# A change to a kernel

A Trainium2 kernel in raw Bass. Each change is traced through the code before it is run; then its result is given, and at the end why.

## The inputs

From the reference program:

~~~python
D_MODEL = 1024
BATCH = 1
SEQ = 512
DEPTH = 1
DEC_BATCH = 1
DEC_SEQ = 1024
PAST_LEN = 128
D_RWKV = 512
RWKV_HEAD = 64
RWKV_HEADS = D_RWKV // RWKV_HEAD
W_LORA = 32
A_LORA = 32
G_LORA = 96
GN_EPS = 64e-5
C_CONV = 512
CONV_W = 31
LN_EPS = 1e-5
N_BRANCHES = 2
N_EXPERTS = 16
D_FF_EXPERT = 1024
CAPACITY_FACTOR = 2
RMS_EPS = 1e-6
RWKV_COLS = 3 * D_RWKV + 2 * W_LORA + 2 * A_LORA + G_LORA
IN_COLS = RWKV_COLS + 2 * C_CONV + N_BRANCHES * D_MODEL
kernel_name = "hybrid_rwkv7_conformer_ec_moe_encoder"
_drawn_inputs = setup_inputs
def setup_inputs(seed: int = 0) -> dict:
    key = jax.random.key(seed)
    ks = jax.random.split(key, 32)
    L, D, E, F = DEPTH, D_MODEL, N_EXPERTS, D_FF_EXPERT
    f32 = jnp.float32
    nrm = lambda k, shape, s: jax.random.normal(k, shape, f32) * s
    return {
        "x_prompt": nrm(ks[0], (BATCH, SEQ, D), 1.0),
        "x_sample": nrm(ks[1], (DEC_BATCH, DEC_SEQ, D), 1.0),
        "norm_mix": 1.0 + nrm(ks[2], (L, D), 0.05),
        "w_in": nrm(ks[3], (L, D, IN_COLS), D ** -0.5),
        "shift_mu_prev": jax.random.uniform(ks[4], (L, RWKV_COLS), f32, 0.0, 0.5),
        "shift_mu_next": jax.random.uniform(ks[5], (L, RWKV_COLS), f32, 0.0, 0.5),
        "decay_w0": jax.random.uniform(ks[6], (L, 2, D_RWKV), f32, -5.0, -1.0),
        "decay_up": nrm(ks[7], (L, 2, W_LORA, D_RWKV), 0.1),
        "iclr_a0": nrm(ks[8], (L, 2, D_RWKV), 0.1),
        "iclr_up": nrm(ks[9], (L, 2, A_LORA, D_RWKV), 0.1),
        "gate_up": nrm(ks[10], (L, G_LORA, D_RWKV), G_LORA ** -0.5),
        "k_k": 0.85 + nrm(ks[11], (L, D_RWKV), 0.05),
        "k_a": 1.0 + nrm(ks[12], (L, D_RWKV), 0.05),
        "r_k": nrm(ks[13], (L, RWKV_HEADS, RWKV_HEAD), 0.1),
        "lnx_w": 1.0 + nrm(ks[14], (L, D_RWKV), 0.05),
        "lnx_b": nrm(ks[15], (L, D_RWKV), 0.02),
        "w_o_rwkv": nrm(ks[16], (L, D_RWKV, D), D_RWKV ** -0.5),
        "dw_kernel": nrm(ks[17], (L, CONV_W, C_CONV), CONV_W ** -0.5),
        "dw_bias": nrm(ks[18], (L, C_CONV), 0.02),
        "conv_ln_w": 1.0 + nrm(ks[19], (L, C_CONV), 0.05),
        "conv_ln_b": nrm(ks[20], (L, C_CONV), 0.02),
        "w_o_conv": nrm(ks[21], (L, C_CONV, D), C_CONV ** -0.5),
        "w_out": nrm(ks[22], (L, D, D), D ** -0.5),
        "norm_ffn": 1.0 + nrm(ks[23], (L, D), 0.05),
        "router_w": nrm(ks[24], (L, D, E), D ** -0.5),
        "router_b": nrm(ks[25], (L, E), 0.01),
        "exp_w_gate": nrm(ks[26], (L, E, D, F), D ** -0.5),
        "exp_w_up": nrm(ks[27], (L, E, D, F), D ** -0.5),
        "exp_w_down": nrm(ks[28], (L, E, F, D), F ** -0.5),
        "norm_final": 1.0 + nrm(ks[29], (D,), 0.05),
    }
def setup_inputs(seed=0):
    import zlib
    import numpy as np
    out = dict(_drawn_inputs(seed))
    spreads = {}
    factors = {'decay_up': 4.592,
     'iclr_a0': 3.725,
     'k_k': 3.644,
     'k_a': 2.898,
     'lnx_w': 3.434,
     'lnx_b': 7.835,
     'dw_bias': 4.051,
     'conv_ln_b': 5.72,
     'router_b': 25.484,
     'conv_ln_w': 3.485,
     'norm_ffn': 2.703}
    for name, (base, spread) in spreads.items():
        noise = np.random.default_rng([zlib.crc32(name.encode()), seed]).standard_normal(out[name].shape)
        drawn = base * np.exp(spread * noise) if base else spread * noise
        out[name] = __import__('jax').numpy.asarray(drawn.astype(out[name].dtype))
    for name, factor in factors.items():
        out[name] = (out[name] * factor).astype(out[name].dtype)
    return out
~~~

## The kernel

This version passes the check below. Parts that the changes do not touch are left out, as marked.

~~~python
import numpy as np
import concourse.bass as bass
from concourse import mybir
from contextlib import ExitStack
F32 = mybir.dt.float32
U32 = mybir.dt.uint32
F32R = mybir.dt.float32r
ALU = mybir.AluOpType
ACT = mybir.ActivationFunctionType
AXIS = mybir.AxisListType
P = 128
D = 1024
KD = D // P
T_PROMPT, T_SAMPLE = 512, 1024
T = T_PROMPT + T_SAMPLE
BLK = 512
NB = T // BLK
DR = 512
HEADS, HD = 8, 64
# ... lines 20 to 23 left out
CC = 512
CT = CC // P
TAPS = 31
PAD = TAPS // 2
E = 16
FF = 1024
CAP = [2 * T_PROMPT // E, 2 * T_SAMPLE // E]
# ... lines 31 to 35 left out
N_CONV, N_GATE, N_TILES = 2 * CT, 2 * KD, 38
# ... lines 37 to 41 left out
for _name, _n in (("norm_mix", KD), ("norm_ffn", KD), ("mu_prev", 14), ("mu_next", 14), ("k_k", HP), ("k_a", HP), ("r_k", HP),
                  ("decay_w0", 2 * HP), ("iclr_a0", 2 * HP), ("dw_bias", CT), ("conv_ln_w", CT), ("conv_ln_b", CT),
                  ("dw_kernel", CT * TAPS)):
# ... lines 45 to 61 left out
    def put(name, value, at=0):
# ... lines 63 to 71 left out
        after = t[:, None] > t[None, :] if d == 0 else t[:, None] < t[None, :]
# ... lines 73 to 113 left out
def allocate(nc, ctx, g):
# ... lines 115 to 119 left out
    def con(name, at=0, n=None, rows=slice(0, P)):
# ... lines 121 to 127 left out
    g.conv_dram = nc.dram_tensor("conv_dram", (P, CT, T), F32).ap()
# ... lines 129 to 148 left out
    for hp, at in enumerate(GROUP_AT):
# ... lines 150 to 156 left out
def small_units():
    units = {}
    for s in range(N_TILES):
# ... lines 160 to 162 left out
        if last is not None:
            for n in range(3):
                units[s, 4 + n] = ("turn", last, n)
            if last % 2 == 1:
                units[s, 7] = ("bonus", last // 2, 0)
# ... lines 168 to 172 left out
def taps_at(s):
    for i, at in enumerate(GROUP_AT):
        n = s - at - 5
        if 0 <= n:
            first = [0, 3, 7, 11, 15, 19, 23, 27, 31] if i < CT - 1 else [0, 3, 7, 11, 15, 20, 26, 31]
            if n + 1 < len(first):
                return [(i, tap) for tap in range(first[n], first[n + 1])]
# ... lines 180 to 195 left out
    at = i % 2 if d == 0 else 1 - i % 2
# ... lines 197 to 218 left out
    e.masks, at = place(WORK_KEY, [P, N_CON_ALL - N_CON])
# ... lines 220 to 222 left out
    e.decay, at = place(at, [HD, 2, NCH, HP, 2])
# ... lines 224 to 226 left out
    e.GB, at = several(at, [P, BASE, BASE], 2)
    e.XB, at = several(at, [P, BASE, 2, BASE], 2)
    (e.outer, e.outer_v), at = several(at, [P, BASE, BASE], 2)
# ... lines 230 to 234 left out
    at = WORK_CIN
# ... lines 236 to 239 left out
    at = WORK_CONV
# ... lines 241 to 243 left out
def scan_front(nc, a, g):
# ... lines 245 to 255 left out
    def mk(name, at=0, n=None):
# ... lines 257 to 290 left out
    def products(pe, d, j, first, second):
# ... lines 292 to 294 left out
        for hp in L4:
            for r in ROWS:
                if d == 0:
                    nc.tensor.matmul(bank[first][r, hp * P:(hp + 1) * P], KB[d][u][r, hp, 1, c],
                                     AR[d][u][r, hp, :, c], start=True, stop=True)
                else:
                    nc.tensor.matmul(bank[first][r, hp * P:hp * P + CH], KB[d][u][r, hp, 1, c],
# ... lines 302 to 328 left out
        for x, n, count, name, at in (((G_, 0, 2, "mask_a", 0), (M_, 1, 1, "mask_b", 0)) if d == 0 else
                                      ((RB_, 0, 1, "mask_a", 3 * HD), (M_, 1, 2, "mask_b", 2 * HD))):
# ... lines 331 to 335 left out
    def masked_c(dve, d, j, pair):
        dve.wait_ge(e.m_c[1], j + 1)
        lo = pair[0]
        src = banks[HD:P, lo:lo + 2, d * HP * CH:(d + 1) * HP * CH]
# ... lines 340 to 355 left out
        tt = nc.vector.tensor_tensor
# ... lines 357 to 370 left out
def project(nc, a, g, block, e):
    with ExitStack() as ctx:
# ... lines 373 to 417 left out
        m_rate, m_keys, m_values, m_bonus, m_turn = (
            sem(f"p_m_{n}") for n in ("rate", "keys", "values", "bonus", "turn"))
        a_rate, a_exp, a_square, a_norm, a_bonus, a_stage = (
            sem(f"p_a_{n}") for n in ("rate", "exp", "square", "norm", "bonus", "stage"))
# ... lines 422 to 427 left out
        span = lambda t, lo=0, hi=T: g.banks[:, 3 * (t % 2) * BLK + lo:3 * (t % 2) * BLK + hi]
# ... lines 429 to 450 left out
        def emptied(u):
# ... lines 452 to 454 left out
            if kind == "bonus":
# ... lines 456 to 549 left out
        def _(pe):
# ... lines 551 to 564 left out
            def first(t, b, k):
# ... lines 566 to 595 left out
            def bonus(q, out):
# ... lines 597 to 611 left out
            def values(hp, b, out):
                pe.wait_ge(shifted, 3 * hp + 4)
                for n in range(4):
                    lo = b * BLK + n * P
                    mm = nc.tensor.transpose(out[:, n * P:(n + 1) * P], val[:, lo:lo + P], g.c("ident"))
                mm.then_inc(m_values, 1)
            def unit(u):
# ... lines 619 to 624 left out
                elif kind == "bonus":
                    bonus(n, out)
# ... lines 627 to 635 left out
            for b in range(NB):
                for t in range(2):
                    if b == 0:
                        pe.wait_ge(w_split, t + 1)
                    for k in range(KD):
                        if t == 0:
                            split_in(b, k)
                        mm = first(t, b, k)
# ... lines 644 to 724 left out
        def _(act):
# ... lines 726 to 728 left out
            def high(t):
                act.wait_ge(w_in, 16 * (t + 1))
                if t >= 2:
                    act.wait_ge(projected, t - 1)
                nc.scalar.activation(w_high[t % 2][:], w[:], ACT.Copy).then_inc(w_high_done, 1)
# ... lines 734 to 742 left out
            def h_top(b, lo, hi):
                for n in range(lo, hi):
# ... lines 745 to 749 left out
            high(0)
# ... lines 751 to 754 left out
            high(1)
# ... lines 756 to 772 left out
            def merge_gate(t, n):
                act.wait_ge(projected, t + 1)
                act.wait_ge(gate_out, 16 * n)
                act.wait_ge(cin_done, min(n // 3 + 1, CT))
# ... lines 777 to 828 left out
            def bonus(q):
                hp, b = divmod(q, NB)
                act.wait_ge(m_bonus, q + 1)
                nc.scalar.activation(g.bonus[:, 4 * b:4 * b + 4, 2 * hp:2 * hp + 2],
                                     unit_bank(number["bonus", q, 0])[:, 0:8].rearrange("p (n h) -> p n h", h=2),
# ... lines 834 to 861 left out
            for s in range(1, N_TILES + 1):
# ... lines 863 to 869 left out
                if s + 1 < N_TILES:
                    high(s + 1)
# ... lines 872 to 884 left out
                if last is not None:
                    stage(("turn", last, 1))
                    stage(("turn", last, 2))
                    if last % 2 == 1:
                        bonus(last // 2)
# ... lines 890 to 895 left out
                if s == N_TILES - 1:
                    act.wait_ge(conv_out, 16 * CT)
# ... lines 898 to 901 left out
        def _(dve):
# ... lines 903 to 942 left out
            def convolve_in(t, i):
                dve.wait_ge(projected, t + 1)
                dve.wait_ge(gated_done, i + 1)
                for lo, hi, shift in ((0, T_PROMPT, PAD), (T_PROMPT, T, 2 * PAD)):
                    ins = tt(cin[:, lo + shift:hi + shift], span(t, lo, hi), gated[:, lo:hi], ALU.mult)
                ins.then_inc(cin_done, 1)
            def convolve(i, tap):
# ... lines 950 to 958 left out
                else:
                    dve.wait_ge(conv_out, 16 * i)
                    for lo, hi, shift in ((0, T_PROMPT, 0), (T_PROMPT, T, PAD)):
                        ins = stt(conv[:, lo:hi], cin[:, lo + shift + tap:hi + shift + tap], wt,
                                  acc[:, lo + shift:hi + shift], ALU.mult, ALU.add)
                    ins.then_inc(conv_done, 1)
                    dve.wait_ge(conv_done, i + 1)
            def shift(t, tile):
                out, n, at = dest(tile), tile - T_LORA, moved.index(tile)
                dve.wait_ge(own_done, at + 1)
                for lo, hi in GROUPS:
                    ch.count(stt(out[:, lo + 1:hi], span(t, lo, hi - 1), g.v("mu_prev", n), out[:, lo + 1:hi],
                                 ALU.mult, ALU.add))
                ch.wait()
                for lo, hi in GROUPS:
                    ins = stt(out[:, lo:hi - 1], span(t, lo + 1, hi), g.v("mu_next", n), out[:, lo:hi - 1],
# ... lines 975 to 1056 left out
            dve.wait_ge(conv_out, 16 * CT)
# ... lines 1058 to 1061 left out
MIX_ORDER = (1, 2, 0)
MIX_TILES = 2 * KD
QT = BLK // P
def scan(nc, a, g, block, e):
    with ExitStack() as ctx:
# ... lines 1067 to 1088 left out
        yb, vt, sq = in_fe(0, 0), in_fe(1, 0), in_fe(0, 1)
        small = sb("small", [P, 4, QT, HEADS])
        heads = lambda v: v.rearrange("p (h c) -> p h c", c=HD)
        each = lambda v: v.unsqueeze(2).to_broadcast([P, HEADS, HD])
        first_rows = lambda q: slice(MIX_ORDER[0] * BLK + q * P, MIX_ORDER[0] * BLK + (q + 1) * P)
        DONE_AT = MIX_ORDER[0] * BLK // CH + BLK // CH - 1
        c_in, c_added, c_sum, c_mean, c_rooted, c_normed = (
            sem(f"s_c_{n}") for n in ("in", "added", "sum", "mean", "rooted", "normed"))
        ln_in, f_centred, f_squared, f_summed, f_rooted, f_normed, f_extra, f_weighed, f_shifted = (
            sem(f"s_f_{n}") for n in ("ln_in", "centred", "squared", "summed", "rooted", "normed", "extra",
# ... lines 1099 to 1115 left out
        def landed(eng, sem4, d, i, each):
            eng.wait_ge(sem4[d][i % 2], each * (i // 2 + 1))
# ... lines 1118 to 1120 left out
        def _(sp):
# ... lines 1122 to 1180 left out
            def finished(i):
# ... lines 1182 to 1184 left out
                for q in range(QT):
                    if i == 0:
                        sp.wait_ge(c_normed, CT)
                        sp.dma_start(ya[q][:], g.y_dram[0, first_rows(q), :]).then_inc(ya_in, 16)
                    else:
# ... lines 1190 to 1194 left out
                        else:
                            sp.dma_start(vt[q], g.v_tok[first_rows(q), :]).then_inc(vt_in, 16)
            for i in range(NCH):
# ... lines 1198 to 1223 left out
                if i == 2:
                    sp.dma_start(cv[:], g.conv_dram[:, :, MIX_ORDER[0] * BLK:(MIX_ORDER[0] + 1) * BLK]).then_inc(c_in, 16)
# ... lines 1226 to 1460 left out
        def _(pool):
# ... lines 1462 to 1492 left out
            def shift(q):
                pool.wait_ge(f_extra, q + 1)
                tt(vt[q], vt[q], lnb[:], ALU.add).then_inc(f_shifted, 1)
# ... lines 1496 to 1525 left out
        def _(dve):
# ... lines 1527 to 1569 left out
            def conv(i):
# ... lines 1571 to 1575 left out
                if i == 6:
                    ch.wait()
                    for k in range(CT):
# ... lines 1579 to 1590 left out
                if i == 11:
                    dve.wait_ge(c_rooted, 2)
                    for k in range(CT):
# ... lines 1594 to 1602 left out
            def centre(q):
# ... lines 1604 to 1606 left out
                ch.link(nc.vector.tensor_reduce(small[:, 0, q, :], heads(ya[q][:]), AXIS.X, ALU.add))
                stt(heads(ya[q][:]), each(small[:, 0, q, :]), -1.0 / HD, heads(ya[q][:]), ALU.mult, ALU.add)\
                    .then_inc(f_centred, 1)
            def variance(q):
                dve.wait_ge(f_squared, q + 1)
                nc.vector.tensor_reduce(small[:, 1, q, :], heads(sq[q]), AXIS.X, ALU.add).then_inc(f_summed, 1)
            def extra(q):
                dve.wait_ge(vt_in, 16 * QT)
                tt(heads(vt[q]), heads(vt[q]), each(g.bonus[:, QT * MIX_ORDER[0] + q, :]), ALU.mult).then_inc(f_extra, 1)
            def normalise():
                dve.wait_ge(f_rooted, 1)
                ch.link(nc.vector.reciprocal(small[:, 3, :, :], small[:, 2, :, :]))
                for q in range(QT):
                    tt(heads(ya[q][:]), heads(ya[q][:]), each(small[:, 3, q, :]), ALU.mult).then_inc(f_normed, 1)
            def joined(q):
                dve.wait_ge(f_weighed, q + 1)
                dve.wait_ge(f_shifted, q + 1)
                tt(ya[q][:], ya[q][:], vt[q], ALU.add)
            def aside(i):
# ... lines 1626 to 1630 left out
                if i == 21:
                    for q in range(QT):
                        variance(q)
                    for q in range(QT):
                        extra(q)
# ... lines 1636 to 1688 left out
def mixing(nc, a, g):
    SLOTS = MIX_TILES * NB
    SEG = 2 * E
    with ExitStack() as ctx:
# ... lines 1693 to 1699 left out
        c_high, c_low = sb("x_c_high", [P, CT, BLK], F32R), sb("x_c_low", [P, CT, BLK], F32R)
# ... lines 1701 to 1705 left out
        sq = [sb(f"x_sq{i}", [P, BLK]) for i in range(CT)]
        ya, lnw, lnb = g.ya, g.lnw, g.lnb
        yb = [sb(f"x_yb{j}", [P, DR]) for j in range(2)]
        vt = [sb(f"x_vt{j}", [P, DR]) for j in range(QT)]
# ... lines 1710 to 1720 left out
        top, top_p = sb("x_top", [48, CAP[1]]), sb("x_top_p", [48, CAP[0]])
        place, place_p = sb("x_place", [48, CAP[1]], U32), sb("x_place_p", [48, CAP[0]], U32)
        first, first_p = sb("x_first", [48, CAP[1]]), sb("x_first_p", [48, 2 * CAP[0]])
        pick, pick_p = sb("x_pick", [48, CAP[1]]), sb("x_pick_p", [48, CAP[0]])
        diff, diff_p = sb("x_diff", [48, CAP[1]]), sb("x_diff_p", [48, CAP[0]])
        rest, rest_p = sb("x_rest", [48, CAP[1]]), sb("x_rest_p", [48, CAP[0]])
        w_in = [sem(f"x_w_in{j}") for j in range(2)]
        g_in, x0_in = [sem(f"x_g_in{j}") for j in range(3)], [sem(f"x_x0_in{j}") for j in range(3)]
        y_in, yb_in = [sem(f"x_y_in{j}") for j in range(QT)], [sem(f"x_yb_in{j}") for j in range(2)]
# ... lines 1730 to 1735 left out
        centred, squared, summed, rooted, normed, extra, done, gate, turned, y_high_done, y_split = (
            sem(f"x_{n}") for n in ("centred", "squared", "summed", "rooted", "normed", "extra", "done", "gate",
# ... lines 1738 to 1750 left out
        tok = lambda n: slice(MIX_ORDER[n] * BLK, (MIX_ORDER[n] + 1) * BLK)
        rows = lambda n, q: slice(MIX_ORDER[n] * BLK + q * P, MIX_ORDER[n] * BLK + (q + 1) * P)
        cols = lambda q: slice(q * P, (q + 1) * P)
        heads = lambda v: v[:].rearrange("p (h c) -> p h c", c=HD)
        each = lambda v: v.unsqueeze(2).to_broadcast([P, HEADS, HD])
# ... lines 1756 to 1764 left out
        later = lambda n, q: QT * (n - 1) + q
# ... lines 1766 to 1768 left out
        with nc.Block() as block:
            @block.sync
            def _(sp):
                def load_w(s):
                    if s >= 2:
                        sp.wait_ge(w_split, s - 1)
                    sp.dma_start(w[s % 2][:], a["w_mix"][s % MIX_TILES, :, :]).then_inc(w_in[s % 2], 16)
# ... lines 1776 to 1786 left out
                def load_y(n, q):
                    sp.wait_ge(turned, later(n, q) + 1)
                    sp.dma_start(ya[q][:], g.y_dram[0, rows(n, q), :]).then_inc(y_in[q], 16)
                    sp.dma_start(vt[q][:], g.v_tok[rows(n, q), :]).then_inc(y_in[q], 16)
                def load_yb(n, q):
                    t = later(n, q)
# ... lines 1793 to 1799 left out
                def load_cv(n):
                    sp.wait_ge(c_split, CT * n)
# ... lines 1802 to 1814 left out
                for s in range(SLOTS):
                    n, j = divmod(s, MIX_TILES)
# ... lines 1817 to 1844 left out
            def _(pool):
                tt = nc.gpsimd.tensor_tensor
                def low(s):
                    pool.wait_ge(w_high_done, s + 1)
                    tt(w_low[s % 2][:], w[s % 2][:], w_high[s % 2][:].bitcast(F32), ALU.subtract).then_inc(w_split, 1)
                def both(n, q):
                    t = later(n, q)
                    pool.wait_ge(y_in[q], 32 * n)
                    pool.wait_ge(yb_in[q % 2], 16 * (t // 2 + 1))
                    tt(ya[q][:], ya[q][:], yb[q % 2][:], ALU.add).then_inc(p_sum, 1)
                def weigh(n, q):
# ... lines 1856 to 1862 stand in the diff
                    tt(c_low[:, i, :], cv[:, i, :], c_high[:, i, :].bitcast(F32), ALU.subtract).then_inc(c_split, 1)
                def x_norm(n, q):
                    t = QT * n + q
                    pool.wait_ge(x_copied, t + 1)
                    pool.wait_ge(inverted, QT * n + 1)
                    pool.wait_ge(h_stored[q % 2], 16 * (t // 2))
                    tt(h[q % 2][:], x_at(n, q), rs[:, 2, q:q + 1].to_broadcast([P, D]), ALU.mult).then_inc(x_scaled, 1)
                    pool.wait_ge(x_scaled, q + 1)
# ... lines 1871 to 1879 left out
                for i in range(CT):
                    conv_low(0, i)
                low(0)
                low(1)
                for s in range(SLOTS):
                    n, j = divmod(s, MIX_TILES)
                    if s >= 1 and s + 1 < SLOTS:
                        low(s + 1)
# ... lines 1888 to 1893 stand in the diff
                        fold_square(j - KD - 1)
                pool.wait_ge(c_in, 48)
                for q in range(QT):
                    x_norm(NB - 1, q)
            @block.tensor
            def _(pe):
                def gate_up(n, q):
                    pe.wait_ge(sg_in, 16 * (n + 1))
# ... lines 1902 to 1920 left out
                def mean(n):
# ... lines 1922 to 1924 left out
                    for i in range(CT):
                        mm = nc.tensor.matmul(small_bank[:], g.c("ones"), cv[:, i, :], start=(i == 0),
                                              stop=(i == CT - 1))
                    mm.then_inc(c_mean, 1)
                def var(n):
                    pe.wait_ge(c_centred, CT * n)
                    for i in range(CT):
                        pe.wait_ge(c_squared, later(n, i) + 1)
                        mm = nc.tensor.matmul(small_bank[:], g.c("ones"), sq[i][:], start=(i == 0), stop=(i == CT - 1))
# ... lines 1934 to 1988 left out
                def turn_picks(n, best, where):
                    slots, r = CAP[n], slice(SEG * n, SEG * n + E)
                    pe.wait_ge(picked, 2 - n)
                    ident = g.c("ident", at=SEG * n, n=E, rows=r)
                    nc.tensor.transpose(score_bank[0:slots, 0:E], best[r, :], ident)
                    nc.tensor.transpose(score_bank[:, E:2 * E], where[r, :], ident).then_inc(picked_t, 1)
                def product(out, s, at, high, low, first, last, k):
                    c = slice(at * P, (at + 1) * P)
                    nc.tensor.matmul(out[:], w_high[s % 2][:, c], high[:, k, :], start=first, stop=False)
                    nc.tensor.matmul(out[:], w_high[s % 2][:, c], low[:, k, :], start=False, stop=False)
                    return nc.tensor.matmul(out[:], w_low[s % 2][:, c], high[:, k, :], start=False, stop=last)
                def branch_c(s, n, j):
# ... lines 2001 to 2005 left out
                    for i in range(CT):
                        if j == 0:
                            pe.wait_ge(c_split, CT * n + i + 1)
                        mm = product(ab_bank(j)[1], s, HP + i, c_high, c_low, i == 0, i == CT - 1, i)
# ... lines 2010 to 2016 left out
                def out(s, n, o):
                    pe.wait_ge(w_split, s + 1)
                    if o < 4:
                        pe.wait_ge(ab_read, KD * n + (7, 8)[o // 2])
                    else:
                        pe.wait_ge(x_done, KD * n + o - 3)
                    for k in range(KD):
                        if o == 0:
                            if k == KD - 1 and n + 1 < NB:
                                for q in range(2):
                                    gate_up(n + 1, q)
                            pe.wait_ge(m_split, KD * n + k + 1)
                        mm = product(out_bank(o), s, k, m_high, m_low, k == 0, k == KD - 1, k)
                    mm.then_inc(tiles, 1)
                pe.wait_ge(g.s_const, 32)
                gate_up(0, 0)
                gate_up(0, 1)
                turn(0, 0)
                gate_up(0, 2)
                turn(0, 1)
                gate_up(0, 3)
                turn(0, 2)
# ... lines 2039 to 2041 left out
                for s in range(SLOTS):
                    n, j = divmod(s, MIX_TILES)
                    more, back = n + 1 < NB, n >= 1
                    if j < KD:
# ... lines 2046 to 2052 left out
                        if j == 1 and back:
                            turn_logits(n - 1)
                        if j == 2 and more:
                            mean(n + 1)
                        if j == 6 and back:
                            turn_aff(n - 1)
                        if j == 4 and more:
                            var(n + 1)
# ... lines 2061 to 2067 stand in the diff
                            turn_picks(1, top, first)
                        if more:
                            if 3 <= o < 3 + QT:
                                turn(n + 1, o - 3)
                            if o in (3, 4):
                                gate_up(n + 1, o - 1)
                n = NB - 1
                sum_squares(False)
                logits(n, 1)
                sum_squares(True)
                turn_logits(n)
                for q in range(QT):
                    turn_x(n, q)
                turn_aff(n)
                turn_picks(0, top_p, first_p)
            @block.scalar
            def _(act):
                def high(s):
                    act.wait_ge(w_in[s % 2], 16 * (s // 2 + 1))
                    if s >= 2:
                        act.wait_ge(tiles, s - 1)
                    nc.scalar.activation(w_high[s % 2][:], w[s % 2][:], ACT.Copy).then_inc(w_high_done, 1)
                def mix_high(n, j):
                    i = KD * n + j
                    act.wait_ge(mixed, i + 1)
                    if n >= 1 and j == 0:
                        act.wait_ge(tiles, MIX_TILES * n)
                    nc.scalar.activation(m_high[:, j, :], ga[i % 3][:], ACT.Copy).then_inc(m_high_done, 1)
                def conv_squares(n):
                    for i in range(CT):
                        act.wait_ge(c_centred, later(n, i) + 1)
# ... lines 2099 to 2105 left out
                def conv_silu(n):
                    for i in range(CT):
                        act.wait_ge(c_normed, later(n, i) + 1)
                        nc.scalar.activation(cv[:, i, :], cv[:, i, :], ACT.Silu, bias=g.v("conv_ln_b", i),
                                             scale=g.v("conv_ln_w", i)).then_inc(c_silu, 1)
                def conv_high(n):
                    if n >= 1:
                        act.wait_ge(tiles, MIX_TILES * (n - 1) + KD)
                    for i in range(CT):
                        if n >= 1:
                            act.wait_ge(c_silu, later(n, i) + 1)
                        nc.scalar.activation(c_high[:, i, :], cv[:, i, :], ACT.Copy).then_inc(c_high_done, 1)
                def square(n, q):
                    act.wait_ge(centred, later(n, q) + 1)
                    act.wait_ge(c_var, n)
                    nc.scalar.activation(sq[q][:], ya[q][:], ACT.Square).then_inc(squared, 1)
                def root(n, q):
                    act.wait_ge(summed, later(n, q) + 1)
                    nc.scalar.activation(small[q][:, 2, :], small[q][:, 1, :], ACT.Sqrt, bias=g.c("eps", 1, 1),
                                         scale=1.0 / HD).then_inc(rooted, 1)
                def y_top(n, q):
                    act.wait_ge(turned, QT * n + q + 1)
                    if n >= 1 and q == 0:
                        act.wait_ge(tiles, MIX_TILES * (n - 1) + KD)
                    nc.scalar.activation(y_high[:, :, cols(q)], turn_bank.rearrange("p (h c) -> p h c", c=P), ACT.Copy)\
                      .then_inc(y_high_done, 1)
# ... lines 2132 to 2181 left out
                y_top(0, 0)
                high(0)
                y_top(0, 1)
                high(1)
                y_top(0, 2)
                y_top(0, 3)
                for s in range(SLOTS):
                    n, j = divmod(s, MIX_TILES)
                    more, back = n + 1 < NB, n >= 1
                    if s >= 1 and s + 1 < SLOTS and j != KD:
# ... lines 2192 to 2199 stand in the diff
                        if 1 <= j < 1 + QT:
                            x_square(n - 1, j - 1)
                            x_copy(n - 1, j - 1)
                            x_root(n - 1, j - 1)
                        if j == 5:
                            exponent(n - 1)
                    if more:
                        if j == 3:
                            conv_squares(n + 1)
                        if j == 5:
                            conv_root(n + 1)
                        if KD + 1 <= j < KD + 1 + QT:
# ... lines 2212 to 2218 stand in the diff
                        if 12 <= j < 12 + QT:
                            y_top(n + 1, j - 12)
                    else:
                        if j == KD:
                            roots_table()
                        if KD + 1 <= j:
                            tile_square(j - KD - 1)
                n = NB - 1
                tile_square(KD - 1)
                logits_out(n)
                roots()
                exponent_table()
                end_copy(0)
# ... lines 2232 to 2236 left out
            def _(dve):
                ch = Chain(dve, dve_step)
                tt, ts, stt = nc.vector.tensor_tensor, nc.vector.tensor_scalar, nc.vector.scalar_tensor_tensor
                def mix(n, j):
# ... lines 2241 to 2245 left out
                    dve.wait_ge(tiles, MIX_TILES * n + j + 1)
# ... lines 2247 to 2254 left out
                def add_x(n, o):
                    i = KD * n + o
                    dve.wait_ge(tiles, MIX_TILES * n + KD + o + 1)
# ... lines 2258 to 2261 left out
                    tt(xt[:, o, :], out_bank(o)[:], x0[i % 3][:], ALU.add).then_inc(x_done, 1)
                def centre(n, q):
                    dve.wait_ge(p_sum, later(n, q) + 1)
                    ch.link(nc.vector.tensor_reduce(small[q][:, 0, :], heads(ya[q]), AXIS.X, ALU.add))
                    stt(heads(ya[q]), each(small[q][:, 0, :]), -1.0 / HD, heads(ya[q]), ALU.mult, ALU.add)\
                        .then_inc(centred, 1)
                def variance(n, q):
                    dve.wait_ge(squared, later(n, q) + 1)
# ... lines 2270 to 2280 stand in the diff
                        dve.wait_ge(p_shifted, later(n, q) + 1)
                        ch.link(tt(ya[q][:], ya[q][:], vt[q][:], ALU.add))
                    dve.wait_ge(gate, QT * n + q + 1)
                    tt(ya[q][:], gate_bank(q)[:], ya[q][:], ALU.mult).then_inc(done, 1)
                def y_rest(n, q):
                    dve.wait_ge(y_high_done, QT * n + q + 1)
                    tt(y_low[:, :, cols(q)], turn_bank.rearrange("p (h c) -> p h c", c=P),
                       y_high[:, :, cols(q)].bitcast(F32), ALU.subtract).then_inc(y_split, 1)
                def conv_centre(n):
                    dve.wait_ge(c_mean, n)
                    for i in range(CT):
                        stt(cv[:, i, :], small_bank[:], -1.0 / CC, cv[:, i, :], ALU.mult, ALU.add).then_inc(c_centred, 1)
# ... lines 2293 to 2300 stand in the diff
                    tt(c_low[:, i, :], cv[:, i, :], c_high[:, i, :].bitcast(F32), ALU.subtract).then_inc(c_split, 1)
                def inverts():
                    t = QT * (NB - 1) + 1
                    dve.wait_ge(x_summed, 1)
                    ch.link(nc.vector.tensor_copy(rs[:, 0, :], sum_bank[:, 0:QT]))
                    dve.wait_ge(x_summed, 2)
                    tt(rs[:, 0, :], last_bank[:, 0:QT], rs[:, 0, :], ALU.add).then_inc(x_squared, 1)
# ... lines 2308 to 2346 left out
                def join(best, where, first, pick, rest, diff, here, far, width):
                    back = slice(None, None, -1)
                    slots = where.shape[1]
                    twice = lambda v: v.unsqueeze(1).to_broadcast([E, first.shape[1] // slots, slots])
                    places = first[here, :].rearrange("p (x c) -> p x c", c=slots)
                    ch.link(nc.vector.tensor_copy(first[pairs, 0:slots], where[pairs, :]))
# ... lines 2353 to 2355 left out
                    ch.link(nc.vector.tensor_copy(rest[here, :], first[far, 0:slots]))
                    ch.link(stt(diff[here, :], rest[here, back], float(width), first[here, 0:slots], ALU.add, ALU.subtract))
# ... lines 2358 to 2360 left out
                def keep(n):
                    dve.wait_ge(picked_t, 2 - n)
                    r = slice(0, CAP[n])
# ... lines 2364 to 2371 left out
                for q in range(2, QT):
                    y_rest(0, q - 2)
                    finish(0, q)
                y_rest(0, 2)
                y_rest(0, 3)
# ... lines 2377 to 2384 left out
                for s in range(SLOTS):
                    n, j = divmod(s, MIX_TILES)
                    more, back = n + 1 < NB, n >= 1
# ... lines 2388 to 2399 left out
                        if j == 4:
                            soften(n - 1)
                        if j == 5:
                            weights(n - 1)
                        if j == 7:
                            fill(n - 1)
                    if more:
                        if j == 3:
# ... lines 2408 to 2416 stand in the diff
                            centre(n + 1, at)
                        if 1 <= at <= QT:
# ... lines 2419 to 2435 stand in the diff
                n = NB - 1
                add_x(n, KD - 1)
                inverts()
                soften(n)
                weights(n)
                fill(n)
                dve.wait_ge(filled, NB)
                for m in range(CAP[0] // 8):
# ... lines 2444 to 2447 left out
def experts(nc, a, g):
    SLOTS = CAP[0] + CAP[1]
    UNITS, RING = 12, 6
    with ExitStack() as ctx:
# ... lines 2452 to 2461 left out
        fold = sb("e_fold", [CAP[0], D])
# ... lines 2463 to 2465 left out
        ye = [sb(f"e_y{n}", [CAP[n], D]) for n in range(2)]
        row = [sb(f"e_row{n}", [P, 1], U32) for n in range(2)]
        own_row = sb("e_own_row", [CAP[0], 1], U32)
        last_row = [own_row, row[1]]
        put = [sb(f"e_put{n}", [CAP[n], 1], U32) for n in range(2)]
        wt = [sb(f"e_wt{n}", [CAP[n], 1]) for n in range(2)]
# ... lines 2472 to 2491 left out
        with nc.Block() as block:
# ... lines 2493 to 2514 left out
            def _(pool):
# ... lines 2516 to 2528 left out
                def rows_out():
                    pool.wait_ge(turned, 4 * E)
                    pool.wait_ge(weights_ready, E)
                    for n in range(2):
                        pool.indirect_dma_start(xe[n][0:CAP[n], :], None, g.xacc,
# ... lines 2534 to 2546 left out
            def _(pe):
                def product(out, left, right, first, last):
                    nc.tensor.matmul(out, left[0], right[0], start=first, stop=False)
                    nc.tensor.matmul(out, left[0], right[1], start=False, stop=False)
                    return nc.tensor.matmul(out, left[1], right[0], start=False, stop=last)
                def turn(e, q):
# ... lines 2553 to 2556 left out
                    for half in range(2):
                        k, at = q + half * KD // 2, half * SLOTS
                        nc.tensor.transpose(g.bank[4 + q][:, at:at + CAP[1]], xe[1][:, k * P:(k + 1) * P],
                                            g.c("ident"))
                    both = g.bank[4 + q][:, 0:2 * SLOTS].rearrange("p (x c) -> p x c", x=2)[:, :, CAP[1]:SLOTS]
# ... lines 2562 to 2588 left out
                def down(e, f):
# ... lines 2590 to 2596 left out
                    for half in range(2):
                        product(g.bank[2 + half][:], (hid_parts[:, f, 0:CAP[1]], hid_parts[:, f, SLOTS + CAP[0]:2 * SLOTS]),
                                (w_high[u][:, at[half]], w_low[u][:, at[half]]), f == 0, f == FT - 1)
                    both = hid_parts[:, f, CAP[1]:SLOTS + CAP[0]]
# ... lines 2601 to 2621 left out
            def _(act):
# ... lines 2623 to 2639 left out
                def fold_low(e):
                    act.wait_ge(down_done, e * FT + FT)
                    act.wait_ge(joined, e * 2)
                    for half in range(2):
                        ins = nc.scalar.activation(fold[:, half * BLK:(half + 1) * BLK],
                                                   g.bank[half][CAP[0]:2 * CAP[0], :], ACT.Copy)
# ... lines 2646 to 2651 left out
                def root(lo, hi):
                    act.wait_ge(squared, hi)
                    nc.scalar.activation(stats[:, lo:hi, 1], stats[:, lo:hi, 0], ACT.Sqrt, bias=g.c("eps", 0, 1),
                                         scale=1.0 / D).then_inc(rooted, 1)
                def row_root(n):
                    act.wait_ge(merged, 4 - 2 * n)
                    act.wait_ge(squared, NT)
                    r, t = slice(0, CAP[n]), NT + n
# ... lines 2660 to 2663 left out
                def expert(e, more=True):
                    for f in range(FT):
# ... lines 2666 to 2677 left out
                        if f >= 1 and (more or f + 5 < UNITS):
                            weights_high(*upcoming(e, f + 5))
                        if not more and f in (5, 6):
                            square(f - 5)
                    if not more:
# ... lines 2683 to 2685 left out
                    if not more:
                        for lo in (3, 6, 9):
                            for t in range(lo, lo + 3):
                                square(t)
                            root(lo, lo + 3)
                    if more:
# ... lines 2692 to 2699 left out
                    if not more:
# ... lines 2701 to 2710 left out
            def _(dve):
# ... lines 2712 to 2720 left out
                def hidden_low(e, f):
                    dve.wait_ge(hid_high_done, e * FT + (f + 1))
                    for lo, hi, to in ((0, CAP[1], SLOTS + CAP[0]), (CAP[1], SLOTS, SLOTS)):
                        ins = tt(hid_parts[:, f, to:to + hi - lo], hid[f % 2][:, lo:hi],
                                 hid_parts[:, f, lo:hi].bitcast(F32), ALU.subtract)
# ... lines 2726 to 2732 left out
                def scale(e):
                    dve.wait_ge(added, e * 32)
                    for n in range(2):
                        nc.vector.tensor_copy(put[n][:], g.index[0:CAP[n], n, bass.ds(e, 1)])
                        ins = nc.vector.tensor_copy(wt[n][:], g.gate[0:CAP[n], n, bass.ds(e, 1)])
# ... lines 2738 to 2744 left out
                    for half in range(2):
                        c = slice(half * BLK, (half + 1) * BLK)
                        tt(ye[0][:, c], g.bank[half][0:CAP[0], :], fold[:, c], ALU.add).then_inc(joined, 1)
# ... lines 2748 to 2758 left out
                def merge(n):
                    dve.wait_ge(gathered, 32)
                    for half in range(2):
                        c = slice(half * BLK, (half + 1) * BLK)
                        src = g.bank[2 + half][:] if n else ye[0][:, c]
                        nc.vector.scalar_tensor_tensor(ye[n][:, c], src, wt[n][:], xe[n][0:CAP[n], c], ALU.mult, ALU.add)\
                            .then_inc(merged, 1)
                def row_normalise(n):
                    r, t = slice(0, CAP[n]), NT + n
# ... lines 2768 to 2772 left out
                def finish(e):
                    dve.wait_ge(added, e * 32)
                    nc.vector.tensor_copy(own_row[:], g.index[0:CAP[0], 0, bass.ds(e, 1)])
                    for n in range(2):
                        ins = nc.vector.tensor_copy(wt[n][:], g.gate[0:CAP[n], n, bass.ds(e, 1)])
# ... lines 2778 to 2785 left out
                    for half in range(2):
                        c = slice(half * BLK, (half + 1) * BLK)
                        tt(ye[0][:, c], g.bank[half][0:CAP[0], :], fold[:, c], ALU.add).then_inc(joined, 1)
# ... lines 2789 to 2794 left out
                def expert(e, more=True):
                    if more:
# ... lines 2797 to 2812 left out
                    if more:
# ... lines 2814 to 2821 left out
                    if more:
# ... lines 2823 to 2833 left out
def encoder(nc, a):
# ... lines 2835 to 2838 left out
    with ExitStack() as ctx:
        allocate(nc, ctx, g)
        with ExitStack() as mix:
            keep = lambda name, shape: mix.enter_context(nc.sbuf_tensor(name, shape, F32))
            g.ends = keep("ends", [P, 2, HP, NCH])
            g.bonus = keep("bonus", [P, T // P, HEADS])
            def share_tiles():
                g.gate = ctx.enter_context(nc.sbuf_tensor("gate", [P, 2, E], F32, side="right"))
                g.index = ctx.enter_context(nc.sbuf_tensor("index", [P, 2, E], U32, side="right"))
                g.pair = ctx.enter_context(nc.sbuf_tensor("pair", [P, E], U32, side="right"))
                share = lambda name, shape: mix.enter_context(nc.sbuf_tensor(name, shape, F32, side="right"))
                g.cv, g.lnw, g.lnb = share("cv", [P, CT, BLK]), share("lnw", [P, DR]), share("lnb", [P, DR])
# ... lines 2851 to 2867 left out
def laid_out(inputs):
# ... lines 2869 to 2874 left out
    for j in range(CT):
# ... lines 2876 to 2884 left out
    vec = np.concatenate([
# ... lines 2886 to 2888 left out
        col(f("dw_bias")[0], CT), col(f("conv_ln_w")[0], CT), col(f("conv_ln_b")[0], CT),
        f("dw_kernel")[0].reshape(TAPS, CT, P).transpose(2, 1, 0).reshape(P, CT * TAPS)], 1)
# ... lines 2891 to 2922 left out
~~~

## The check

Each version is built for the chip and then run in the instruction-level simulator with its race detector on. The run must end, and the outputs must be finite and agree with the reference within bounds. A version can fail by a data race, a semaphore race, a deadlock, NaN or inf, wrong values, a read of memory that it has not written, or a refusal by the build. The simulator fills memory that was never written with NaN and refuses most reads of bytes that still belong to an earlier tile.

## Change 1, to the kernel above

~~~diff
--- before.py
+++ after.py
@@ -1856,7 +1856,8 @@
                     t = later(n, q)
                     pool.wait_ge(normed, t + 1)
                     tt(ya[q][:], ya[q][:], lnw[:], ALU.mult).then_inc(p_weighed, 1)
-                    pool.wait_ge(extra, t + 1)
+                def shift_extra(n, q):
+                    pool.wait_ge(extra, later(n, q) + 1)
                     tt(vt[q][:], vt[q][:], lnb[:], ALU.add).then_inc(p_shifted, 1)
                 def conv_low(n, i):
                     pool.wait_ge(c_high_done, CT * n + i + 1)
@@ -1888,6 +1889,8 @@
                     if n + 1 < NB:
                         if 3 <= j < 3 + QT:
                             both(n + 1, j - 3)
+                        if 5 <= j < 5 + QT:
+                            shift_extra(n + 1, j - 5)
                         if KD + 1 <= j < KD + 1 + QT:
                             weigh(n + 1, j - KD - 1)
                     elif KD + 2 <= j:
@@ -2061,7 +2064,7 @@
                     else:
                         o = j - KD
                         out(s, n, o)
-                        if o == 4:
+                        if o == 5:
                             pe.wait_ge(rw_done, 2)
                             logits(n, 0)
                         if not more and o == KD - 2:
@@ -2192,8 +2195,8 @@
                         high(s + 1)
                     if 1 <= j <= KD:
                         mix_high(n, j - 1)
-                    if j == KD:
-                        high(s + 1)
+                    if j == KD - 1:
+                        high(s + 2)
                     if back:
                         if j == 1:
                             logits_out(n - 1)
@@ -2212,7 +2215,7 @@
                             root(n + 1, j - KD - 1)
                         if KD <= j < KD + QT:
                             square(n + 1, j - KD)
-                        if j == 7:
+                        if j == KD:
                             conv_silu(n + 1)
                         if j == KD + 1:
                             conv_high(n + 1)
@@ -2270,11 +2273,13 @@
                     nc.vector.tensor_reduce(small[q][:, 1, :], heads(sq[q]), AXIS.X, ALU.add).then_inc(summed, 1)
                 def normalise(n, q):
                     t = later(n, q)
-                    at = QT * MIX_ORDER[n] + q
-                    tt(heads(vt[q]), heads(vt[q]), each(g.bonus[:, at, :]), ALU.mult).then_inc(extra, 1)
                     dve.wait_ge(rooted, t + 1)
                     ch.link(nc.vector.reciprocal(small[q][:, 3, :], small[q][:, 2, :]))
                     tt(heads(ya[q]), heads(ya[q]), each(small[q][:, 3, :]), ALU.mult).then_inc(normed, 1)
+                def add_bonus(n, q):
+                    at = QT * MIX_ORDER[n] + q
+                    dve.wait_ge(y_in[q], 32 * n)
+                    tt(heads(vt[q]), heads(vt[q]), each(g.bonus[:, at, :]), ALU.mult).then_inc(extra, 1)
                 def finish(n, q):
                     if n >= 1:
                         dve.wait_ge(p_weighed, later(n, q) + 1)
@@ -2293,8 +2298,8 @@
                 def conv_invert(n):
                     dve.wait_ge(c_rooted, n)
                     ch.link(nc.vector.reciprocal(cinv[:], cinv[:]))
-                def conv_normalise(n):
-                    for i in range(CT):
+                def conv_normalise(n, lo, hi):
+                    for i in range(lo, hi):
                         tt(cv[:, i, :], cv[:, i, :], cinv[:], ALU.mult).then_inc(c_normed, 1)
                 def conv_low(n, i):
                     dve.wait_ge(c_high_done, CT * n + i + 1)
@@ -2408,9 +2413,13 @@
                             conv_centre(n + 1)
                         if j == 5:
                             conv_invert(n + 1)
-                        if j == 6:
-                            conv_normalise(n + 1)
+                        if j in (6, 7):
+                            conv_normalise(n + 1, 2 * (j - 6), 2 * (j - 6) + 2)
+                        if 4 <= j < 4 + QT:
+                            add_bonus(n + 1, j - 4)
                         at = j - KD
+                        if 4 <= at < 4 + QT:
+                            y_rest(n + 1, at - 4)
                         if 1 <= at <= QT:
                             variance(n + 1, at - 1)
                         if 0 <= at < QT:
@@ -2419,17 +2428,15 @@
                             normalise(n + 1, at - 1)
                         if 2 <= at < 2 + QT:
                             finish(n + 1, at - 2)
-                        if at in (1, 2):
+                        if at in (6, 7):
                             for i in range(2):
-                                conv_low(n + 1, 2 * (at - 1) + i)
-                        if 4 <= at < 4 + QT:
-                            y_rest(n + 1, at - 4)
+                                conv_low(n + 1, 2 * (at - 6) + i)
                     elif j >= KD:
-                        rounds = range(3 * (j - KD), min(3 * (j - KD) + 3, CAP[1] // 8))
+                        rounds = range(2 * (j - KD), 2 * (j - KD) + 2) if j < KD + CAP[1] // 16 else ()
                         dve.wait_ge(filled, n)
                         for m in rounds:
                             pick_eight(score, top, place, pairs, m)
-                        if j == MIX_TILES - 2:
+                        if j == MIX_TILES - 3:
                             join(top, place, first, pick, rest, diff, tail, lead, BLK)
                         if j == MIX_TILES - 1:
                             keep(1)
~~~

### Trace

1. Hunks in order, with `KD`=8, `QT`=4, `MIX_TILES`=16, `NB`=3, `CT`=4, `SLOTS`=48:
   - Pool: `weigh` splits; `shift_extra` waits `extra` and writes `vt[q]`.
   - Pool loop: `shift_extra(n+1, j-5)` runs at j=5..8.
   - PE: `logits(n, 0)` moves from o=4 to o=5.
   - ACT: `high(s+1)` at j=8 becomes `high(s+2)` at j=7 (`w_high`, `tiles`, `w_in`).
   - ACT: `conv_silu(n+1)` moves from j=7 to j=8.
   - DVE: the bonus multiply leaves `normalise` for `add_bonus`, with a `y_in[q]` wait.
   - DVE: `conv_normalise` takes a range.
   - DVE loop: `conv_normalise` is halved over j=6,7; `add_bonus` runs at j=4..7; `y_rest` moves before `variance`; `conv_low` moves to at=6,7; the pick rounds go from three to two per slot; `join` moves from j=14 to j=13.

2. Bonus path. `add_bonus(n+1, q)` runs at j=4+q, `shift_extra` at j=5+q. Does `vt[q]` hold its data at the first read? `load_y` gives `y_in[q]` two increments of 16 per n, so `dve.wait_ge(y_in[q], 32 * n)` called with n+1=1 needs 32, both loads. `load_y` itself waits `turned` ≥ q+1 for n=1, so for n=0 it depends only on the turns issued ahead of the loop. `extra` then reaches 4(n)+q+1 in q order, which is what `shift_extra` waits for. `vt` is then read in `finish`, behind `p_shifted` ≥ later+1. The order holds without the old position inside `normalise`.

3. ACT weights. At n=0, s=7 the slot issues `high(8)`, `mix_high(0, 6)`, `high(9)`. `high(9)` writes `w_high[1]`, last read by PE tile 7; `act.wait_ge(tiles, s - 1)` with s=9 asks for tiles ≥ 8, which is tile 7 finished. Could PE tile 7 need a later ACT instruction? Its weights come from `high(7)`, issued at s=6. No printed wait of that tile names anything ACT issues later. At j=8 the head is skipped by `j != KD`; at j=9 the head issues `high(10)`. Each index comes once. The last case, s=39, calls `high(41)`, below 48.

4. `conv_silu(1)` at j=8 waits `c_normed` ≥ 1..4; DVE gives two at j=6 and two at j=7. `conv_high(1)` at j=9 waits for `c_silu`. `conv_invert` at j=5 uses `ch.link` before the reads of `cinv`. Nothing open there.

5. DVE `conv_low` at slots 14 and 15 waits `c_high_done`, raised at ACT slot 9, and PE needs `c_split` only at the next block's j=0. `load_cv` waits `c_split` too; its slot on the SP queue is left out, so no finding is drawn from it.

6. `y_rest` ahead of `variance`. Does its wait depend on something DVE does later in the same slot? Take n=0, s=12, at=4. The DVE order is now:
   - `y_rest(1, 0)`: `dve.wait_ge(y_high_done, QT * n + q + 1)` needs 5.
   - `variance(1, 3)`, from `1 <= at <= QT`, which raises `summed` to 4.
   - then `normalise(1, 3)` and `finish(1, 2)`.

   Only `y_top` calls are printed as raising `y_high_done`. The four `y_top(0, q)` give 4; the fifth is `y_top(1, 0)`, issued on ACT under `if 12 <= j < 12 + QT:`, so at s=12.

7. ACT order at s=12, n=0: `high(13)`, then `root(n + 1, j - KD - 1)` = `root(1, 3)`, since j=12 lies in 9..12, and only afterwards `y_top(1, 0)`. `root(1, 3)` does `act.wait_ge(summed, later(n, q) + 1)` with later(1,3)=3, so it needs `summed` ≥ 4.

   `summed` stands at 3 after `variance(1, 0..2)` at at=1..3. The fourth increment is `variance(1, 3)`, queued on DVE behind `y_rest(1, 0)`.

8. The cycle is: DVE `y_rest(1,0)` waits for ACT `y_top(1,0)`; ACT reaches it only past `root(1,3)`; `root(1,3)` waits for DVE `variance(1,3)`; DVE reaches that only past `y_rest(1,0)`. Can another increment break it? `variance` is the printed source of `summed`, one per call, and is for n ≥ 1 only; the printed prologue calls `finish(0, q)` and `y_rest(0, q)`, which need none. Semaphore waits block their in-order queues; the Trainium skill's PSUM page states that ScalarE and VectorE queues are strict FIFO. Timing cannot avoid this. In the old order `variance(1, 3)` came before `y_rest(1, 0)`, and the cycle did not exist.

9. Does something earlier stop the run? Slots 8 to 11: `square(1, 0..3)` at j=8..11 follow `centre(1, 0..3)` on DVE at the same slots; `root(1, 0..2)` at j=9..11 follow `variance` at at=1..3. `y_rest` is not yet due. PE `turn(1, 0)` at o=3 waits for work from `finish(1, 0)` at at=2. No circular wait is seen before s=12.

10. Pick rounds, n=2. `CAP[1]`=128, so 16 rounds are wanted. The new range gives two per slot for j in 8..15, since `KD + CAP[1] // 16` = 16. By j=13 twelve rounds have run: columns 0..95. `join` at j=13 copies `where[pairs, :]`, all 128 columns, while the rounds of j=14,15 have not filled 96..127. Those bytes of `place` are unwritten by the rounds then, a second fault. It belongs to s=45, after the stop at s=12.

11. PE `logits(n, 0)` at o=5 waits `rw_done` ≥ 2. Moving it one slot later adds no dependency visible in the printed lines.

12. Ranking: the cycle of steps 6 to 8 is certain on every schedule and is reached in block n=0, slot 12. The premature `join` would be met in block n=2, which the run never reaches. The forecast is a deadlock between the VectorE and ScalarE queues.

Verdict before the run: it deadlocks (chance of passing: 2 in 100).

### Result

The version deadlocked.

~~~text
DeadlockException: Deadlock detected!
simulate(): machine quiescent with 26 timeline(s) still parked — deadlock:
  core 0 I-15849: parked on SemWait { wait: SyncWait { sync_type: semaphore, id: 132, ant_name: Some("x_x_done"), wait_mode: sem_ge_imm, wait_value: Some(5), wait_reg: None }, receive_overhead_ns: 0 }
  core 0 I-16132: parked on SemWait { wait: SyncWait { sync_type: semaphore, id: 140, ant_name: Some("x_normed"), wait_mode: sem_ge_imm, wait_value: Some(4), wait_reg: None }, receive_overhead_ns: 35 }
  core 0 I-16688: parked on SemWait { wait: SyncWait { sync_type: semaphore, id: 146, ant_name: Some("x_y_split"), wait_mode: sem_ge_imm, wait_value: Some(5), wait_reg: None }, receive_overhead_ns: 29 }
[cut]
~~~

## Trying a fix

Steps 6 to 8 found it: `x_normed` ≥ 4 is `weigh(1, 3)`, and `x_y_split` ≥ 5 likely `turn(1, 1)`, both behind `y_rest(1, 0)`. The message is cut. With `root(1, 3)` ahead of `y_top(1, 0)` on ACT, `variance` must precede `y_rest`. Step 10's early `join` must follow all 16 rounds.

~~~diff
--- before.py
+++ after.py
@@ -2419,8 +2419,8 @@
                             add_bonus(n + 1, j - 4)
                         at = j - KD
+                        if 1 <= at <= QT:
+                            variance(n + 1, at - 1)
                         if 4 <= at < 4 + QT:
                             y_rest(n + 1, at - 4)
-                        if 1 <= at <= QT:
-                            variance(n + 1, at - 1)
                         if 0 <= at < QT:
                             centre(n + 1, at)
@@ -2437,5 +2437,5 @@
                         for m in rounds:
                             pick_eight(score, top, place, pairs, m)
-                        if j == MIX_TILES - 3:
+                        if j == MIX_TILES - 1:
                             join(top, place, first, pick, rest, diff, tail, lead, BLK)
                         if j == MIX_TILES - 1:
~~~

`variance(1, 3)` now releases `root(1, 3)`, then `y_top(1, 0)` and `y_rest(1, 0)`. `finish(1, 0)` lies two slots earlier. At slot 15 `join` follows all 16 rounds and precedes `keep(1)`. `turn_picks` waits there after `out(46, 2, 6)`, whose result `add_x` likely needs in that slot, so no new cycle appears. The left-out slot of `load_cv`, against the late `conv_low`, is the main remaining risk. Chance of passing: 84 in 100.

The patched version passed the check.

The run confirms that the patched version finishes with right values in the check; it was not run on a chip. The cycle is cured, at the price of `y_rest` no longer preceding `variance` and `join` losing its early slot. The `join` hunk was not tested alone. Three rounds per slot would also have filled `place` by j=13. The forecast's "`turn_picks` waits there" is loose: `o == KD - 2` issues it in PE slot 14. The slot of `add_x` was a guess at left-out lines, and that of `load_cv` was left open.

## Why change 1 failed

The rule is that a wait on an in-order queue must not stand ahead of work that the wait's own producer needs first. The order comes from the code, and the Trainium skill's PSUM page states strict FIFO for both engines. In the original kernel `variance` stood before `y_rest`, which protected the same Scalar order. A chip would hang too (not run).

The trace in hindsight. The forecast was right, and steps 6 to 8 decided it. The printed part of the message shows neither wait of the cycle, `y_high_done` ≥ 5 or `summed` ≥ 4; its `x_normed` line shows a waiter behind `y_rest(1, 0)`, and its `x_y_split` line waits for the increment that `y_rest(1, 0)` would make. Step 10 named a second fault, the early `join`, which the deadlock hides, so no run showed it. The patched version lacks it: two rounds per slot complete all 16 by j=15, and `join` follows them in that slot. Step 5 left the `load_cv` slot open on left-out lines; the patched version keeps the late `conv_low` and passes, which closes that doubt for the check only. Step 11 judged the `logits` move on printed waits alone; the patched version keeps that move too.

To carry over. When a call is moved earlier on one in-order queue, follow its wait to the producing engine and check every wait queued ahead of that producer, since one may need work the moved call now precedes.
